# A change to a kernel

A Trainium2 kernel in raw Bass. Each change is traced through the code before it is run; then its result is given, and at the end why.

## The inputs

From the reference program:

~~~python
D_MODEL = 1024
BATCH = 1
SEQ = 256
DEPTH = 1
HEAD_DIM = 64
N_HEADS_A = 8
N_KV_A = 2
GQA_GROUP = N_HEADS_A // N_KV_A
N_HEADS_B = 8
WIDTH_A = N_HEADS_A * HEAD_DIM
WIDTH_B = N_HEADS_B * HEAD_DIM
KV_WIDTH_A = N_KV_A * HEAD_DIM
IN_WIDTH = WIDTH_A + 2 * KV_WIDTH_A + 3 * WIDTH_B
D_FF = 2816
CONV_WIDTH = 3
GRID_W = 64
ROPE_THETA = 10000.0
ROPE_AXIS_DIM = HEAD_DIM // 2
Q_BLOCK = 128
DIL_BLOCK = 64
DILATED_PATTERNS = ((128, 1), (512, 4), (2048, 16))
NORM_EPS = 1e-6
NEG_INF = -1e30
DEPTH_2 = 2
CTX_LEN = 256
ATT_HEADS = 8
ATT_HEAD_DIM = 64
ATT_QK_DIM = ATT_HEADS * 2 * ATT_HEAD_DIM
ATT_V_DIM = ATT_HEADS * 2 * ATT_HEAD_DIM
ROPE_BASE = 10000.0
ROPE_PAIRS = ATT_HEAD_DIM // 4
SSD_D_INNER = 2 * D_MODEL
SSD_HEAD_DIM = 64
SSD_HEADS = SSD_D_INNER // SSD_HEAD_DIM
SSD_GROUPS = 8
SSD_STATE = 128
SSD_CONV = 5
SSD_CHUNK = 128
SSD_CONV_DIM = SSD_D_INNER + 2 * SSD_GROUPS * SSD_STATE
D_FF_2 = 4 * D_MODEL
N_BRANCH = 2
N_MOD = 6
_drawn_inputs = setup_inputs
def setup_inputs(seed=0):
    out = dict(first_inputs(seed))
    for name, value in second_inputs(seed + 1).items():
        if name != "x":
            out[name + "_2"] = value
    return out
def setup_inputs(seed=0):
    import zlib
    import numpy as np
    out = dict(_drawn_inputs(seed))
    spreads = {}
    factors = {'conv_b': 4.52,
     'norm_mix_g_2': 4.553,
     'conv_b_2': 8.0,
     'ssd_d_2': 8.0,
     'ssd_norm_g_2': 7.683,
     'lambda_q1_2': 4.79,
     'lambda_k1_2': 8.0,
     'lambda_q2_2': 8.0,
     'lambda_k2_2': 8.0,
     'attn_subln_g_2': 8.0}
    for name, (base, spread) in spreads.items():
        noise = np.random.default_rng([zlib.crc32(name.encode()), seed]).standard_normal(out[name].shape)
        drawn = base * np.exp(spread * noise) if base else spread * noise
        out[name] = __import__('jax').numpy.asarray(drawn.astype(out[name].dtype))
    for name, factor in factors.items():
        out[name] = (out[name] * factor).astype(out[name].dtype)
    return out
~~~

## The kernel

This version passes the check below. Parts that the changes do not touch are left out, as marked.

~~~python
from contextlib import ExitStack, contextmanager
import numpy as np
import concourse.bass as bass
from concourse import mybir
F32 = mybir.dt.float32
F32R = mybir.dt.float32r
ALU = mybir.AluOpType
ACT = mybir.ActivationFunctionType
AX = mybir.AxisListType
P = 128
SEQ = 256
T = 2 * SEQ
# ... lines 13 to 15 left out
TT = T // P
HD = 64
# ... lines 18 to 23 left out
GROUPS = 8
GH = 4
GW = GH * HD
# ... lines 27 to 66 left out
class Counts:
    def __init__(self, eng):
        self.eng, self.n, self.i, self.per = eng, {}, None, {}
    def skip(self, sem, k=1):
        self.n[sem.name] = self.n.get(sem.name, 0) + k
    def value(self, sem):
        n = self.n.get(sem.name, 0)
        if self.i is not None and self.per.get(sem.name):
            return self.i * self.per[sem.name] + n
        return n
    def made(self, sem, k=1):
        self.skip(sem, k)
        return sem, k
    def need(self, sem, k=1):
        self.skip(sem, k)
        return sem, self.value(sem)
# ... lines 83 to 96 left out
def two_blocks(nc, a, const, out):
    with ExitStack() as ctx:
        def sb(name, shape):
            return ctx.enter_context(nc.sbuf_tensor(name, shape, F32))
        def sem(name):
            return ctx.enter_context(nc.semaphore(name))
        PS = ctx.enter_context(nc.psum_tensor("PS", [P, 8, 512], F32))
        n_const = const.shape[1]
        K = sb("constants", [P, n_const])
        AT, n_work = {}, 0
        with ExitStack() as plain:
            def work(name, *shape):
# ... lines 109 to 111 left out
                return plain.enter_context(nc.sbuf_tensor(name, [P, *shape], F32))
# ... lines 113 to 115 left out
            big1 = work("big1", 8192)
            big2 = work("big2", 8192)
            mid_v = work("mid_v", 4096)
            mid_o = work("mid_o", 4096)
            mid_a = work("mid_a", 4096)
        R = ctx.enter_context(nc.sbuf_tensor("rounded", [P, n_work], F32R))
        def view(buf, at, *dims):
            n = int(np.prod(dims))
            flat = buf[:, at:at + n]
            if len(dims) == 1:
                return flat
            if len(dims) == 2:
                return flat.rearrange("p (a b) -> p a b", a=dims[0])
            return flat.rearrange("p (a b c) -> p a b c", a=dims[0], b=dims[1])
        ident, heads, ones, turn1, turn2, t_gt, t_lt, t_le, t_ge = (
# ... lines 131 to 184 left out
        by_head = sb("by_head", [P, TT, 7 * SSD_HEADS])
        dt, dta, wst = (by_head[:, :, n * 64:(n + 1) * 64] for n in range(3))
        of_group = sb("of_group", [P, TT, 7, GH])
        edec = sb("edec", [P, TT, 192])
        rms = ctanh_b[:, :]
        xin = view(mid_o, 0, TT, D)
        const_loaded, tables_loaded, x_loaded, vec_loaded, small_loaded = map(
# ... lines 192 to 205 left out
        squares, mean_sq, rms_ready, scaled = map(sem, ("squares", "mean_sq", "rms_ready", "scaled"))
        vec_ready, lam_sum, lam_exp, cond_tanh, cond_ready, mods_ready = map(
            sem, ("vec_ready", "lam_sum", "lam_exp", "cond_tanh", "cond_ready", "mods_ready"))
        head_sq, head_ms, head_rms, head_normed, rot_ready, rot_done = map(
            sem, ("head_sq", "head_ms", "head_rms", "head_normed", "rot_ready", "rot_done"))
        s_ready, max_ready, p_ready, a_ready, t_ready, at_ready, o_ready, o_done = map(
            sem, ("s_ready", "max_ready", "p_ready", "a_ready", "t_ready", "at_ready", "o_ready", "o_done"))
        y_squared, y_summed, tok_rms, tok_scaled = map(sem, ("y_squared", "y_summed", "tok_rms", "tok_scaled"))
        conv_mid, taps_done, gate_act = map(sem, ("conv_mid", "taps_done", "gate_act"))
# ... lines 215 to 220 stand in the diff
        xw_ready, xd_ready, st_ready, hin_ready, y_ready, y_done = map(
            sem, ("xw_ready", "xd_ready", "st_ready", "hin_ready", "y_ready", "y_done"))
        split_ready = sem("split_ready")
        round_ready = sem("round_ready")
# ... lines 225 to 229 left out
        relu_ready, squared = map(sem, ("relu_ready", "squared"))
        gated, out_ready, stored = map(sem, ("gated", "out_ready", "stored"))
        slab_loaded, slab_freed, slab_used, first_slab, up_slabs = [], [], [], {}, []
        def part_of_slab(at, n, kt, width):
            return view(R, at[n % len(at)], kt, width)
        def lo_slab(s, kt, width):
            return view(R, AT["ring"] + s * SLAB, kt, width)
# ... lines 237 to 248 left out
        raw1 = view(big1, 0, 14, SEQ)
        sq1 = view(big2, 0, 14, SEQ)
        v1 = view(mid_v, 0, LT, 640)
        rot1 = view(big1, 14 * SEQ, 3, 2 * SEQ)
# ... lines 253 to 255 left out
        qT = [view(big1, 0, KT, T), view(big1, 0, KT, SEQ)]
        kT = view(big1, KT * T, KT, T)
        v2 = view(mid_v, 0, TT, D)
        rot2 = edec[:, :, :].rearrange("p t n -> p (t n)")[:, 0:2 * SEQ].rearrange("p (a b) -> p a b", a=2)
        mod_rows = rot2
        o2 = view(mid_o, 0, TT, D)
# ... lines 262 to 265 left out
        yg = view(big2, 0, TT, SSD_IN)
        junk = view(mid_v, 0, SSD_IN)
# ... lines 268 to 271 left out
        y_diag = view(K, 9 * P, TT, P)
        def slabs_at(*names):
            return [AT[name] + n * SLAB for name in names for n in range(2)]
        mix_at = [slabs_at("big2"), [AT["mid_a"] + SLAB, AT["big1"] + SLAB] + slabs_at("big2")]
        first_q = [slabs_at("mid_v"), [AT["mid_a"] + SLAB, AT["mid_a"]]]
        gate_at = [slabs_at("big2"), [AT["big1"] + 2 * SLAB, AT["big1"] + 3 * SLAB] + slabs_at("big2")]
        mlp_at = [slabs_at("mid_o"), slabs_at("mid_a") + [AT["mid_o"] + SLAB, AT["mid_o"]]]
        first_mlp = [[AT["big1"] + 2 * SLAB, AT["big1"] + 3 * SLAB], mlp_at[1][0:2]]
        out_sq = [view(big1, 0, KT, T), view(mid_v, SLAB, KT, SEQ)]
        h_hi, h_lo = view(R, AT["mid_o"], KT, T), view(R, AT["big2"] + KT * T, KT, T)
        def by_layer(name, tiles_n, at=0):
            return [view(R, AT[name] + at, tiles_n, T), view(R, AT[name] + at, tiles_n, SEQ)]
        att_hi, att_lo = by_layer("big1", KT), by_layer("big1", KT, KT * T)
        y_hi = by_layer("big1", YT)
        def y_lo(l, f):
            cols = T if l == 0 else SEQ
            return view(R, (AT["mid_v"] if f < KT else AT["mid_a"]) + f % KT * cols, cols)
        hs_hi, hs_lo = view(R, AT["mid_o"], KT, T), view(R, AT["hT"], KT, T)
        def half_hi(s):
            return AT["ring"] + s * SLAB + SLAB // 2
        def group_hi(s, q):
            return half_hi(s) if q < 2 else AT["xT"] + (q - 2) * SLAB
        back = [view(mid_o, 0, KT, T), view(mid_o, 0, KT, SEQ)]
        merged_hi, merged_lo = by_layer("hT", KT), by_layer("mid_o", KT)
        hm_hi = [view(R, AT["mid_v"], KT, T), view(R, AT["mid_v"], KT, SEQ)]
        hm_lo = view(R, AT["hT"], KT, T)
        ffn_hi, ffn_lo = view(R, AT["big1"], FFT, SEQ), view(R, AT["big2"] + 8 * SEQ, FFT, SEQ)
        up_at = slabs_at("mid_o") + [AT["mid_a"]]
        up_rest_at = [AT["mid_a"] + SLAB, AT["mid_v"] + SLAB, AT["big1"] + 3 * SLAB]
        down_at = slabs_at("mid_a", "mid_o")
        hid_hi, hid_lo = ([view(R, AT[big], YT, T), view(R, AT[big], HIDT, SEQ)] for big in ("big1", "big2"))
        chans = [[view(mid_a, 4 * T * (n ^ l), 4, T) for n in range(2)] for l in range(LAYERS)]
        at = 9 * P
        ctanh = [K[:, at:at + T], ctanh_b[:, :]]
        sz = [view(big1, 7168, TT, GW), view(K, at + 4 * SEQ, TT, GW)]
        xtok = view(big1, 0, TT, GW)
# ... lines 308 to 322 stand in the diff
            return range(TT) if l == 0 else range(LT)
        F_STATES = [2, 3, 0]
        B_STATES = [3, 2, 1]
        HF = {3: 0, 0: 1, 1: 2}
        HB = {2: 3, 1: 4, 0: 5}
        def units2(l):
            return [(h, q) for h in range(HEADS) for q in range(TT if l == 0 else LT)]
        UNITS1 = [(kind, hp, q) for kind in "AB" for hp in range(4) for q in range(LT)]
        EARLY, LATE = 12, 12
        def spread(units, first, count):
            at = {}
            for n in range(count):
                at[n * units // count] = first + n
# ... lines 336 to 339 left out
        def _(sp):
# ... lines 341 to 352 left out
            sp.dma_start(xin[:, LT:TT, :], a["ctx_2"][0].rearrange("(t p) d -> p t d", p=P)).then_inc(x_loaded, 16)
# ... lines 354 to 359 left out
            def load(parts, tiles_after):
                s = len(done) % SLOTS
                freed(len(done))
                for dst, src in parts(s):
                    sp.dma_start(dst, src).then_inc(slot_loaded[s], 16)
                booked((tile_ready, total[0] + tiles_after), len(parts(s)))
# ... lines 366 to 375 left out
            def slabs(n, kt, width, src, tiles_done, body=SLOTS, parts=None):
                parts = parts or (lambda s, j: [(slot(s, kt, width), src(j))])
                turns = n // body
                first = body if turns >= 3 else n
                for j in range(first):
                    load(lambda s: parts(s, j), tiles_done(j + 1))
                if turns >= 3:
                    slope = tiles_done(2 * body) - tiles_done(body)
                    s0 = len(done) - body
                    with sp.Fori(1, turns) as i:
                        for q in range(body):
                            s = (s0 + q) % SLOTS
                            sp.wait_ge(tile_ready, i * slope + (total[0] + tiles_done(body + q - SLOTS + 1) - slope))
                            for dst, part in parts(s, i * body + q):
                                sp.dma_start(dst, part).then_inc(slot_loaded[s], 16)
                    for j in range(body, body * turns):
                        booked((tile_ready, total[0] + tiles_done(j + 1)), len(parts(0, 0)))
                    for j in range(body * turns, n):
                        load(lambda s: parts(s, j), tiles_done(j + 1))
# ... lines 395 to 398 left out
            slabs(1, KT, 256, None, lambda j: 2 * j, parts=lambda s, j: [
# ... lines 400 to 484 left out
        def _(pe):
# ... lines 486 to 535 left out
            def to_features(n, rhs, cols, freed, kt=KT, width=256, halves=1, loads=1, body=None,
# ... lines 537 to 561 left out
                def side_by_side():
# ... lines 563 to 566 left out
                    parts = []
# ... lines 568 to 745 left out
            for l in range(LAYERS):
# ... lines 747 to 774 left out
                def outputs2(u):
                    h, q = units[u]
                    k0, nt = (0, TT) if q < LT else (LT, LT)
# ... lines 778 to 789 left out
                for u in range(n_u + 1):
                    if u + 2 < n_u:
                        scores2(u + 2)
                    if u < n_u:
                        turn_weights(u, TT if units[u][1] < LT else LT)
# ... lines 795 to 800 left out
                to_tokens(1, 64, TT, dve_freed)
# ... lines 802 to 807 left out
                def decay_sums(n):
# ... lines 809 to 813 left out
                    for m, lhs, r0, w in ((0, t_gt, 0, 32), (32, t_le, 0, 32), (64, t_lt, 32, 32), (96, t_ge, 32, 32),
                                          (128, ones, 0, 64)):
                        mm = pe.matmul(PS[:, 4 + t, m:m + w], lhs, dta[:, t, r0:r0 + w], start=True, stop=True)
# ... lines 817 to 820 left out
                ny = len(y_chunks(l))
                nz = ny // 2
# ... lines 823 to 826 left out
                def product(n, parts=range(2)):
# ... lines 828 to 830 left out
                    if parts[0] == 0:
# ... lines 832 to 837 left out
                    w_hi, w_lo = view(R, group_hi(s, q), KT, width), lo_slab(s, KT, width)
                    if n < 4:
                        m, cols = (P, q_cols) if n == 3 else (0, T)
                        for k in range(KT):
                            for w, x in ((w_hi, hs_hi), (w_hi, hs_lo), (w_lo, hs_hi)):
                                mm = pe.matmul(PS[:, b, 0:cols], w[:, k, m:m + P], x[:, k, 0:cols], start=(k == 0 and x is hs_hi and w is w_hi),
                                               stop=(k == KT - 1 and w is w_lo))
                    else:
                        for t in parts:
                            t0 = (2 * (n - 4) + t) * P
                            for k in range(KT):
                                for w, x in ((w_hi, hs_hi), (w_hi, hs_lo), (w_lo, hs_hi)):
                                    mm = pe.matmul(PS[:, b, t * GW:(t + 1) * GW], x[:, k, t0:t0 + P], w[:, k, :],
                                                   start=(k == 0 and x is hs_hi and w is w_hi),
                                                   stop=(k == KT - 1 and w is w_lo))
                    if n < 4 or parts[-1] == 1:
                        mm.then_inc(*c.made(tile_ready))
                def turn_group(p, first):
                    pe.wait_ge(*c.need(chan_ready, 2))
                    if not first:
# ... lines 858 to 865 left out
                    for t in range(TT):
                        mm = pe.transpose(PS[:, 5, t * P:(t + 1) * P], ch[:, 2, t * P:(t + 1) * P], ident)
                    mm.then_inc(*c.made(tok_turned))
                    pe.wait_ge(*c.need(chan_ready))
                    for t in range(ny):
                        mm = pe.matmul(PS[:, 6, t * P:(t + 1) * P], ch[:, 2, t * P:(t + 1) * P], ch[:, 3, t * P:(t + 1) * P],
# ... lines 872 to 883 stand in the diff
                    pe.wait_ge(*c.need(xw_ready, 6))
                    for n, t in enumerate(F_STATES + B_STATES):
                        mm = pe.matmul(PS[:, 3 + n // 2, (n % 2) * GW:(n % 2 + 1) * GW], btok[:, t, :], xw[:, n, :],
                                       start=True, stop=True)
                    mm.then_inc(*c.made(st_ready))
                def chunk(t, p):
                    pe.wait_ge(*c.need(m_ready))
                    if t == 0:
                        pe.wait_ge(*c.need(hin_ready, 2 * GH))
                    else:
                        pe.wait_ge(*c.need(y_done))
                    for r in range(GH):
                        pe.matmul(PS[:, 3 + t % 2, r * HD:(r + 1) * HD], ex[:, t % 2, r * P:(r + 1) * P],
                                  xtok[:, t, r * HD:(r + 1) * HD], start=True, stop=True)
                    for d, hs in enumerate((HF, HB)):
                        if t in hs:
                            mm = pe.matmul(PS[:, 5, d * GW:(d + 1) * GW], chans[l][p][:, 3, t * P:(t + 1) * P],
                                           hin[:, hs[t], :], start=True, stop=True)
                    mm.then_inc(*c.made(y_ready))
# ... lines 903 to 911 stand in the diff
                    chunk(0, p)
                    if ny > 2:
                        seg(2)
                    if products:
                        product(3)
                    if ny > 2:
                        chunk(1, p)
                        seg(3)
# ... lines 920 to 925 left out
                    chunk(ny - 1, p)
                    if products:
                        product(last, range(1, 2))
                        if next_one:
                            product(0)
                for n in range(4 + nz):
                    product(n)
# ... lines 933 to 939 stand in the diff
                with c.loop(GROUPS // 2 - 2, [(q, 2 * k) for q, k in counted]):
                    turn_of(1)
                    turn_of(0)
                turn_of(1)
                turn_of(0, next_one=False)
                def skip_gate(j, rows=range(KT)):
                    s, b = (s0 + j) % SLOTS, j % 3
                    if rows[0] == 0:
                        c.skip(slot_loaded[s], 16)
                        pe.wait_ge(*c.need(split_ready))
                        if j >= 3:
                            pe.wait_ge(*c.need(act_freed))
                        elif freed_before[j]:
                            pe.wait_ge(*c.need(dve_freed, freed_before[j]))
                    w_hi, w_lo = view(R, half_hi(s), KT, P), lo_slab(s, KT, P)
                    for k in rows:
                        for w, x in ((w_hi, hs_hi), (w_hi, hs_lo), (w_lo, hs_hi)):
                            mm = pe.matmul(PS[:, b, 0:q_cols], w[:, k, :], x[:, k, 0:q_cols],
                                           start=(k == 0 and x is hs_hi and w is w_hi), stop=(k == KT - 1 and w is w_lo))
                    if rows[-1] == KT - 1:
                        mm.then_inc(*c.made(tile_ready))
# ... lines 961 to 968 stand in the diff
                    chunk(0, 1)
                    seg(2)
                    skip_gate(3)
                    chunk(1, 1)
                    seg(3)
                    skip_gate(4)
                    chunk(2, 1)
                    skip_gate(5, range(KT // 2))
                    chunk(3, 1)
                    skip_gate(5, range(KT // 2, KT))
                else:
                    skip_gate(3)
                    chunk(0, 1)
                    skip_gate(4)
                    chunk(1, 1)
                    skip_gate(5)
                pe.wait_ge(*c.need(y_done))
                slab[0] += 4 * GROUPS + KT
                tile[0] += (4 + nz) * GROUPS + KT
                def turn_scaled(f):
# ... lines 989 to 991 left out
                    for t in range(ny):
# ... lines 993 to 995 left out
                pe.wait_ge(*c.need(tok_scaled, ny))
# ... lines 997 to 999 left out
                skip_gate(6)
                skip_gate(7)
# ... lines 1002 to 1006 left out
                to_features(4, lambda k: merged_hi[l][:, k, :], q_cols, dve_freed, rest=lambda k: merged_lo[l][:, k, :],
                            hi_at=gate_at[l], row_ready=rows(), aside=2, after=one_behind(out_sq[l], q_cols, first=2))
# ... lines 1009 to 1030 left out
        def _(act):
# ... lines 1032 to 1048 left out
            def root(cols):
                act.wait_ge(*c.need(mean_sq))
                act.activation(PS[:, 4, 0:cols], PS[:, 4, 0:cols], ACT.Sqrt, scale=1.0 / D, bias=eps[:, 0:1])\
# ... lines 1052 to 1057 left out
            def round_first(slabs, n, at):
                act.wait_ge(*slab_loaded[slabs[n]])
                act.activation(view(R, at[n], SLAB), ring[:, slabs[n] % SLOTS, :], ACT.Copy).then_inc(*c.made(round_ready))
            def unload(dst, cols, func=ACT.Copy, scale=1.0):
# ... lines 1062 to 1064 left out
                act.activation(dst, PS[:, b:b + 1, 0:cols], func, scale=scale).then_inc(*c.made(act_freed))
# ... lines 1066 to 1082 left out
            def turned_to(dst, n, gain=None, freed=turned_freed):
# ... lines 1084 to 1086 left out
                if gain is None:
                    act.activation(dst, PS[:, b, 0:n], ACT.Copy).then_inc(*c.made(freed))
                else:
                    act.activation(dst, PS[:, b, 0:n], ACT.Copy, scale=gain).then_inc(*c.made(freed))
# ... lines 1091 to 1100 left out
            for e, name in enumerate(("c_2", "c_ctx_2")):
                act.activation(craw[:, :, e], V[:, rows[name]:rows[name] + KT], ACT.Copy).then_inc(*c.made(act_step))
            act.wait_ge(*c.sofar(act_step))
            act.activation(ctan[:, :, :], craw[:, :, :], ACT.Tanh, scale=0.5).then_inc(*c.made(cond_tanh))
# ... lines 1105 to 1107 left out
            def unload_head(j):
# ... lines 1109 to 1112 left out
                act.activation(raw1[:, j, :], PS[:, b, 0:SEQ], ACT.Copy).then_inc(*c.made(act_freed))
            def head_roots(n):
                act.wait_ge(*c.need(head_ms))
                act.activation(sq1[:, 2 * n:2 * n + 2, :], PS[:, 4 + n % 4, :].rearrange("p (a b) -> p a b", a=2), ACT.Sqrt,
                               scale=1.0 / HD, bias=eps[:, 0:1]).then_inc(*c.made(head_rms))
# ... lines 1118 to 1142 left out
            def weightsT(u, n):
# ... lines 1144 to 1146 left out
                act.activation(amatT[:, u % 2, 0:n], PS[:, 6, 0:n], ACT.Copy).then_inc(*c.made(at_ready))
# ... lines 1148 to 1174 left out
            for k in range(KT):
                act.wait_ge(*c.need(scaled))
                act.activation(hm_hi[1][:, k, :], PS[:, 5 + k % 3, 0:SEQ], ACT.Copy).then_inc(*c.made(hi_ready))
# ... lines 1178 to 1200 left out
            for l in range(LAYERS):
                halves = 2 if l == 0 else 1
                q_cols = halves * SEQ
                ny = len(y_chunks(l))
# ... lines 1205 to 1284 left out
                act.activation(stat[:, 224:224 + ny * HEADS], stat[:, 192:192 + ny * HEADS], ACT.Sqrt, scale=1.0 / P,
# ... lines 1286 to 1289 left out
                c.skip(tok_scaled, ny)
                passed(TT)
                c.skip(dve_freed, TT)
# ... lines 1293 to 1295 left out
                def round_of_group(g, q):
                    s, words = (s0 + q) % SLOTS, SLAB // 2 if q < 2 else SLAB
                    loaded, at = slab_loaded[s0 + q]
                    act.wait_ge(loaded, g * (32 if q == 2 else 16) + at)
                    act.activation(view(R, group_hi(s, q), words), ring[:, s, 0:words], ACT.Copy).then_inc(*c.made(round_ready))
# ... lines 1301 to 1303 left out
                act.activation(dtx[2][:, :, :], dtx[1][:, :, :], ACT.Exp, scale=-1.0).then_inc(*c.made(dt_exp))
                for k in range(KT // 2):
                    act.activation(hs_hi[:, k, :], hT[:, k, :], ACT.Copy).then_inc(*c.made(hi_ready))
                act.wait_ge(*c.need(dt_one))
                act.activation(dtx[4][:, :, :], dtx[3][:, :, :], ACT.Ln).then_inc(*c.made(dt_ln))
                for k in range(KT // 2, KT):
                    act.activation(hs_hi[:, k, :], hT[:, k, :], ACT.Copy).then_inc(*c.made(hi_ready))
                act.wait_ge(*c.sofar(put_aside))
                for q in range(2):
                    round_of_group(0, q)
                for t in range(TT):
                    if t == TT - 1:
                        round_of_group(0, 2)
# ... lines 1317 to 1328 left out
                nz = ny // 2
# ... lines 1330 to 1334 left out
                def middle(g, p, j):
                    act.wait_ge(*c.need(tile_ready))
                    st, off = (2, j) if j < 2 else (1, 16 + 8 * (j - 2))
                    cols = cols_of(j)
                    act.activation(chans[l][p][:, j, 0:cols], PS[:, j % 3, 0:cols], ACT.Identity, scale=V[:, bass.ds(g * st + (cw + 64 + off), 1)],
                                   bias=V[:, bass.ds(g * st + (cb + off), 1)]).then_inc(*c.made(conv_mid))
                def tanh_of(p, j):
                    cols = cols_of(j)
                    act.wait_ge(*c.need(dve_freed))
                    _, used = c.need(chan_ready)
                    if c.i is not None or used > 0:
                        act.wait_ge(chan_ready, used)
                    act.activation(ctanh[j % 2][:, 0:cols], chans[l][p][:, j, 0:cols], ACT.Tanh).then_inc(*c.made(conv_tanh))
                def gate_of_z(p, b):
                    act.wait_ge(*c.need(tile_ready))
                    act.activation(sz[p][:, 2 * b:2 * b + 2, :], PS[:, (4 + b) % 3, :].rearrange("p (t n) -> p t n", t=2), ACT.Tanh,
                                   scale=0.5).then_inc(*c.made(z_tanh))
                def to_tok(first):
                    if not first:
                        act.wait_ge(*c.need(xd_ready, ny))
                    for n in range(2):
                        act.wait_ge(*c.need(tok_turned))
                        act.activation(xtok[:, 2 * n:2 * n + 2, :], PS[:, 3 + n, :].rearrange("p (t n) -> p t n", t=2), ACT.Copy)\
                            .then_inc(*c.made(tok_ready))
                    act.wait_ge(*c.need(tok_turned))
                    act.activation(btok[:, :, :], PS[:, 5, :].rearrange("p (t n) -> p t n", t=TT), ACT.Copy)\
                        .then_inc(*c.made(tok_ready))
# ... lines 1362 to 1367 stand in the diff
                        act.wait_ge(*c.sofar(act_step))
                        act.wait_ge(*c.sofar(done))
                        act.activation(squares_out, yg[:, t, bass.ds(g * GW, GW)], ACT.Square,
                                       accum_out=stat[:, bass.ds(g + (128 + t * GROUPS), 1)]).then_inc(*c.made(done))
                g0 = first_slab["gs", l]
                def round_of_gate(j):
                    s = (g0 + j) % SLOTS
                    act.wait_ge(*slab_loaded[g0 + j])
                    act.activation(view(R, half_hi(s), SLAB // 2), ring[:, s, 0:SLAB // 2], ACT.Copy).then_inc(*c.made(round_ready))
                def skip_gate(j):
                    act.wait_ge(*c.need(tile_ready))
                    act.activation(gs[:, j, 0:q_cols], PS[:, j % 3, 0:q_cols], ACT.Tanh, scale=0.5).then_inc(*c.made(act_freed))
                def turn_of(g, p, last=None, first=False):
# ... lines 1381 to 1404 stand in the diff
                        tanh_of(1 - p, 2)
                    tanh_of(1 - p, 3)
                    if after:
                        round_of_group(g + 1, 2)
                    else:
                        round_of_gate(2)
                    gate_of_z(1 - p, nz - 1)
                    c.skip(dve_freed, nz)
                    if after:
# ... lines 1414 to 1436 stand in the diff
                    middle(0, 0, j)
                    tanh_of(0, j)
                    if j == 2:
                        for q in range(2):
                            round_of_group(1, q)
                round_of_group(1, 2)
                for b in range(nz):
# ... lines 1444 to 1449 stand in the diff
                    turn_of(g, 1 - g % 2, g - 2)
                last_turn()
                act.activation(spare[:, 0:1], eps[:, 0:1], ACT.Sqrt)
                squares_of(GROUPS - 1, y_squared)
                c.skip(chan_ready, 2)
                c.skip(xd_ready, ny)
                tile[0] += (4 + nz) * GROUPS + KT
                act.wait_ge(*c.need(y_summed))
                act.activation(stat[:, 160:160 + ny], stat[:, 168:168 + ny], ACT.Sqrt, scale=1.0 / SSD_IN, bias=eps[:, 0:1])\
                    .then_inc(*c.made(tok_rms))
                c.skip(tok_scaled, ny)
# ... lines 1461 to 1467 left out
                for j in range(5, KT):
                    skip_gate(j)
# ... lines 1470 to 1473 left out
                for k in range(KT):
# ... lines 1475 to 1477 left out
                    act.activation(merged_hi[l][:, k, :], back[l][:, k, :], ACT.Copy).then_inc(*c.made(hi_ready))
# ... lines 1479 to 1498 left out
                def square(n):
# ... lines 1500 to 1504 left out
                    act.activation(hid_hi[l][:, n:n + 1, :], PS[:, b:b + 1, 0:q_cols], ACT.Copy).then_inc(*c.made(hi_ready))
# ... lines 1506 to 1534 left out
            for b in range(2):
                for t in range(LT):
# ... lines 1537 to 1539 left out
                    act.activation(res[:, t, 512 * b:512 * (b + 1)], PS[:, bk, :], ACT.Copy).then_inc(*c.made(out_ready))
# ... lines 1541 to 1543 left out
        def _(dve):
# ... lines 1545 to 1556 left out
            def bc_mid(ap, n):
                return ap.unsqueeze(1).broadcast_to([P, n, ap.shape[1]])
# ... lines 1559 to 1592 left out
            def rest_of(lo, x, hi):
                dve.wait_ge(*c.need(hi_ready))
                dve.tensor_tensor(lo, x, hi, ALU.subtract).then_inc(*c.made(lo_ready))
# ... lines 1596 to 1770 left out
            for l in range(LAYERS):
                halves = 2 if l == 0 else 1
                q_cols = halves * SEQ
                ny = len(y_chunks(l))
# ... lines 1775 to 1864 left out
                dve.tensor_tensor(dta[:, :, :], dt[:, :, :], bc_mid(neg_a[:, l, :], TT), ALU.mult).then_inc(*c.made(dta_ready))
# ... lines 1866 to 1878 left out
                dve.wait_ge(*c.need(dec_exp, TT))
# ... lines 1880 to 1883 left out
                nz = ny // 2
                cw = rows["conv_w_2"] + l * 160
                def heads_of(buf, t, c0, g, n=HD):
                    return buf[:, t, bass.ds(g * GH + c0, GH)].unsqueeze(2).broadcast_to([P, GH, n])
                def per_head(ap):
                    return ap.rearrange("p (r n) -> p r n", r=GH)
                def taps(g, p, j):
# ... lines 1891 to 1896 left out
                    for n, d in enumerate((-2, -1, 1, 2)):
# ... lines 1898 to 1918 left out
                def masks():
                    dve.wait_ge(*c.need(cb_ready))
                    cbp = PS[:, 6, 0:ny * P].rearrange("p (t l) -> p t l", t=ny)
                    step(dve.tensor_tensor(cb_lo[:, 0:ny, :], cbp, bc_mid(t_le, ny), ALU.mult))
                    dve.tensor_tensor(cb_up[:, 0:ny, :], cbp, bc_mid(t_ge, ny), ALU.mult).then_inc(*c.made(cb_masked))
                    settle(cb_masked)
                def weights(g, t):
                    dve.wait_ge(*c.need(dtu_ready))
                    for r in range(GH):
                        m = dt_up[:, t % 2, r * P:(r + 1) * P]
                        step(dve.scalar_tensor_tensor(out=m, in0=cb_lo[:, t, :], scalar=dt[:, t, g * GH + r:g * GH + r + 1], in1=m,
# ... lines 1930 to 1933 left out
                def starts(g):
                    dve.wait_ge(*c.need(st_ready))
                    st = [PS[:, 3 + n // 2, (n % 2) * GW:(n % 2 + 1) * GW] for n in range(6)]
                    for d in range(2):
                        step(dve.tensor_copy(hin[:, 3 * d, :], st[3 * d]))
                    for n in range(1, 3):
                        settle()
                        for d, order in enumerate((F_STATES, B_STATES)):
                            for r in range(GH):
                                e, m = 128 + 32 * d + g * GH + r, slice(r * HD, (r + 1) * HD)
                                ins = dve.scalar_tensor_tensor(out=hin[:, 3 * d + n, m], in0=hin[:, 3 * d + n - 1, m],
                                                               scalar=edec[:, order[n], e:e + 1], in1=st[3 * d + n][:, m],
                                                               op0=ALU.mult, op1=ALU.add)
                                if n == 2:
                                    ins.then_inc(*c.made(hin_ready))
                                else:
                                    step(ins)
                def outputs(g, p, t):
                    dve.wait_ge(*c.need(y_ready))
                    dve.wait_ge(*c.need(xd_ready))
                    step(dve.tensor_tensor(ys, PS[:, 3 + t % 2, 0:GW], xd[:, t % 2, :], ALU.add))
                    for d, hs in enumerate((HF, HB)):
                        if t in hs:
                            settle()
                            for r in range(GH):
                                e, m = 32 + 64 * d + g * GH + r, slice(r * HD, (r + 1) * HD)
                                step(dve.scalar_tensor_tensor(out=ys[:, m], in0=PS[:, 5, d * GW + r * HD:d * GW + (r + 1) * HD],
# ... lines 1961 to 1963 left out
                    dve.scalar_tensor_tensor(out=yg[:, t, bass.ds(g * GW, GW)], in0=ys, scalar=0.5, in1=sz[p][:, t, :],
                                             op0=ALU.mult, op1=ALU.mult).then_inc(*c.made(y_done))
                    settle(y_done)
                def turn_of(g, p, products=True):
                    nxt = g + 1
                    masks()
                    if products:
                        taps(nxt, 1 - p, 0)
# ... lines 1972 to 1979 stand in the diff
                    if products:
                        silu(1 - p, 1)
                        taps(nxt, 1 - p, 2)
                    if ny > 2:
# ... lines 1984 to 1996 left out
                    else:
                        if products:
                            taps(nxt, 1 - p, 3)
                        outputs(g, p, 1)
                        if products:
# ... lines 2002 to 2007 stand in the diff
                for b in range(nz):
                    gate_of_z(0, b)
                for g in range(GROUPS - 1):
                    turn_of(g, g % 2)
                turn_of(GROUPS - 1, 1, products=False)
                tile[0] += (4 + nz) * GROUPS
                dve.wait_ge(*c.need(y_squared, ny))
                dve.reduce_sum(stat[:, 168:168 + ny], stat[:, 128:128 + ny * GROUPS].rearrange("p (t g) -> p t g", t=ny), AX.X)\
                    .then_inc(*c.made(y_summed))
                dve.wait_ge(*c.need(tok_rms))
                step(dve.reciprocal(stat[:, 192:192 + ny], stat[:, 160:160 + ny]))
                settle()
                for t in range(ny):
# ... lines 2021 to 2048 left out
                def rest_of_mlp(k):
                    dve.wait_ge(*c.need(hi_ready, halves))
                    for e in range(halves):
                        r = slice(e * SEQ, (e + 1) * SEQ)
                        dve.scalar_tensor_tensor(out=hm_lo[:, k, r], in0=PS[:, 5 + k % 3, r], scalar=mod[:, 24 + k, e:e + 1],
                                                 in1=hm_hi[l][:, k, r], op0=ALU.add, op1=ALU.subtract)\
# ... lines 2055 to 2061 left out
                def rest_of_hidden(n, b):
                    dve.wait_ge(*c.need(hi_ready))
                    dve.tensor_tensor(hid_lo[l][:, n, :], PS[:, b, 0:q_cols], hid_hi[l][:, n, :], ALU.subtract)\
# ... lines 2065 to 2085 left out
        def _(pool):
# ... lines 2087 to 2092 left out
            def bc_mid(ap, n):
                return ap.unsqueeze(1).broadcast_to([P, n, ap.shape[1]])
            def heads_of(t, kind, n):
                return of_group[:, t, kind, :].unsqueeze(2).broadcast_to([P, GH, n])
            def per_head(ap):
                return ap.rearrange("p (r n) -> p r n", r=GH)
            for l in range(LAYERS):
                for n, name in enumerate(("lambda_q1_2", "lambda_k1_2", "lambda_q2_2", "lambda_k2_2")):
                    pool.dma_start(lam_in[:, l, n, :], a[name][l:l + 1, :].broadcast_to([P, HD])).then_inc(small_loaded, 16)
                for n, name in enumerate(("dt_bias_f_2", "dt_bias_b_2", "a_log_f_2", "a_log_b_2", "ssd_d_2")):
# ... lines 2103 to 2107 left out
            def rest_in_place(s, hi_at, lo_at, size):
                raw, hi, lo = ring[:, s, :], view(R, hi_at, size), view(R, lo_at, size)
                for r in in_pieces(size):
                    ins = pool.tensor_tensor(lo[:, r], raw[:, r], hi[:, r], ALU.subtract)
                ins.then_inc(*c.made(split_ready))
            def rests(slabs, at, body=SLOTS, size=SLAB, lo_at=None):
                with c.loop(len(slabs) // body, [(round_ready, body), (split_ready, body)]):
                    for q in range(body):
                        s = slabs[q] % SLOTS
                        pool.wait_ge(*c.need(round_ready))
                        lo = lo_at[q] if lo_at else AT["ring"] + s * SLAB
                        rest_in_place(s, at[q % len(at)], lo, size)
            def split(slabs, hi_at):
                def one(q, i, slope, free_slope):
# ... lines 2122 to 2127 left out
                    raw, hi = ring[:, s, :], view(R, hi_at[n % 2], SLAB)
# ... lines 2129 to 2132 left out
                    rest_in_place(s, hi_at[n % 2], AT["ring"] + s * SLAB, SLAB)
# ... lines 2134 to 2144 left out
            def first_rests(slabs, at):
                for n, hi_at in enumerate(at):
                    pool.wait_ge(*c.need(round_ready))
                    rest_in_place(slabs[n] % SLOTS, hi_at, AT["ring"] + slabs[n] % SLOTS * SLAB, SLAB)
# ... lines 2149 to 2152 left out
            for l in range(LAYERS):
                ny = len(y_chunks(l))
# ... lines 2155 to 2171 left out
                def rest_of_group(q):
                    s, words = (s0 + q) % SLOTS, SLAB // 2 if q < 2 else SLAB
                    pool.wait_ge(*c.need(round_ready))
                    rest_in_place(s, group_hi(s, q), AT["ring"] + s * SLAB, words)
# ... lines 2176 to 2181 left out
                def rest_of_gate(j):
                    s = (s0 + j) % SLOTS
                    pool.wait_ge(*c.need(round_ready))
                    rest_in_place(s, half_hi(s), AT["ring"] + s * SLAB, SLAB // 2)
                def group(g, first=False):
                    nxt, after = g + 1 < GROUPS, g + 2 < GROUPS
                    pool.tensor_copy(of_group[:, :, :, :].rearrange("p t k r -> p (t k) r"),
# ... lines 2189 to 2201 stand in the diff
                        pool.tensor_tensor(per_head(dt_up[:, t % 2, :]), bc_mid(cb_up[:, t, :], GH), heads_of(t, 1, P),
                                           ALU.mult).then_inc(*c.made(dtu_ready))
                    def skip_of(t):
                        if t >= 2:
                            pool.wait_ge(*c.need(y_done))
# ... lines 2207 to 2214 stand in the diff
                        rest_of_gate(2)
                    pool.wait_ge(*c.need(tok_ready, 3))
                    for n, t in enumerate(F_STATES + B_STATES):
                        pool.tensor_tensor(per_head(xw[:, n, :]), per_head(xtok[:, t, :]), heads_of(t, 4 + n // 3, HD),
                                           ALU.mult).then_inc(*c.made(xw_ready))
# ... lines 2220 to 2227 stand in the diff
                        rest_of_group(3)
                    else:
                        rest_of_gate(3)
                    for t in range(2):
# ... lines 2232 to 2235 left out
                        if t + 2 < ny:
# ... lines 2237 to 2239 left out
                        if t + 2 < ny:
                            skip_of(t + 2)
                    if not nxt:
                        for j in range(6, KT):
                            rest_of_gate(j)
                    c.skip(m_ready, 2)
                    c.skip(y_done, 2)
# ... lines 2247 to 2253 stand in the diff
                    split_slabs.extend([s0, s0 + 1])
                    split(range(s0 + 2, s0 + 4), gate_at[l])
                    split(range(s0 + 4, s0 + KT), gate_at[l])
                    split(range(s0 + KT, s0 + KT + 4), gate_at[l])
# ... lines 2258 to 2293 left out
~~~

## The check

Each version is built for the chip and then run in the instruction-level simulator with its race detector on. The run must end, and the outputs must be finite and agree with the reference within bounds. A version can fail by a data race, a semaphore race, a deadlock, NaN or inf, wrong values, a read of memory that it has not written, or a refusal by the build. The simulator fills memory that was never written with NaN and refuses most reads of bytes that still belong to an earlier tile.

## Change 1, to the kernel above

~~~diff
--- before.py
+++ after.py
@@ -215,6 +215,7 @@
         dt_abs, dt_exp, dt_one, dt_ln, dta_ready, dec_ready, dec_exp = map(
             sem, ("dt_abs", "dt_exp", "dt_one", "dt_ln", "dta_ready", "dec_ready", "dec_exp"))
         conv_tanh, chan_ready, z_tanh = map(sem, ("conv_tanh", "chan_ready", "z_tanh"))
+        dta_rounded, dta_split = map(sem, ("dta_rounded", "dta_split"))
         tok_turned, tok_ready, cb_ready, cb_masked, seg_in, seg_ready, e_ready, dtu_ready, m_ready = map(
             sem, ("tok_turned", "tok_ready", "cb_ready", "cb_masked", "seg_in", "seg_ready", "e_ready",
                   "dtu_ready", "m_ready"))
@@ -308,15 +309,15 @@
         btok = view(big1, 1024, TT, P)
         cb_lo = view(big1, 1536, TT, P)
         cb_up = view(big1, 2048, TT, P)
-        seg_f = view(big1, 2560, 2, GH, P)
-        seg_b = view(big1, 3584, 2, GH, P)
+        seg_parts = [[view(R, AT["big1"] + 2560 + (2 * d + n) * GH * P, GH * P) for n in range(2)] for d in range(2)]
+        dta_hi, dta_lo = view(R, AT["mid_v"] + 3328, TT, 64), view(R, AT["big1"] + 5632, TT, 64)
+        dta_parts = [view(mid_v, 3328, TT, 64), view(big1, 5632, TT, 64)]
+        tri = [view(R, AT["big1"] + 5888 + n * P, P) for n in range(2)]
         ex = view(big1, 4608, 2, GH * P)
-        dt_lo = view(big1, 5632, GH, P)
         dt_up = view(big1, 6144, 2, GH * P)
         xw = view(mid_v, 0, 6, GW)
         hin = view(mid_v, 1536, 6, GW)
         ys = view(mid_v, 3072, GW)
-        yi = view(mid_v, 3328, GW)
         xd = view(mid_v, 3584, 2, GW)
         dtx = [view(big2, KT * T + n * 256, TT, 2 * SSD_HEADS) for n in range(6)]
         def y_chunks(l):
@@ -872,12 +873,13 @@
                                        start=True, stop=True)
                     mm.then_inc(*c.made(cb_ready))
                 def seg(t):
-                    pe.wait_ge(*c.need(seg_in, 2))
+                    pe.wait_ge(*c.need(seg_in, 4 * GH))
                     if t == 1:
                         pe.wait_ge(*c.need(cb_masked))
-                    for lhs, rhs in ((t_gt, seg_f), (t_lt, seg_b)):
-                        mm = pe.matmul(PS[:, 7 - t % 2, :], lhs, rhs[:, t % 2, :, :].rearrange("p r l -> p (r l)"),
-                                       start=lhs is t_gt, stop=lhs is t_lt)
+                    for lhs, parts in zip(tri, seg_parts):
+                        for part in parts:
+                            mm = pe.matmul(PS[:, 7 - t % 2, :], lhs, part, start=part is seg_parts[0][0],
+                                           stop=part is seg_parts[1][1])
                     mm.then_inc(*c.made(seg_ready))
                 def states():
                     pe.wait_ge(*c.need(tok_ready, 3))
@@ -903,9 +905,9 @@
                 def turn_of(p, products=True, first=False, next_one=True):
                     turn_group(p, first)
                     seg(0)
-                    seg(1)
                     if products:
                         product(1)
+                    seg(1)
                     states()
                     if products:
                         product(2)
@@ -933,7 +935,7 @@
                 product(0)
                 turn_of(0, first=True)
                 counted = [(tile_ready, 4 + nz), (dve_freed, 4 + nz), (chan_ready, 4), (tok_turned, 3),
-                           (cb_ready, 1), (seg_in, 2 * ny), (cb_masked, 1), (seg_ready, ny), (tok_ready, 3),
+                           (cb_ready, 1), (seg_in, 4 * GH * ny), (cb_masked, 1), (seg_ready, ny), (tok_ready, 3),
                            (xw_ready, 6), (st_ready, 1), (m_ready, ny), (hin_ready, 2 * GH), (y_done, ny),
                            (y_ready, ny), (split_ready, 4)]
                 counted += [(slot_loaded[(s0 + q) % SLOTS], 32 if q == 2 else 16) for q in range(4)]
@@ -961,8 +963,8 @@
                 turn_group(1, False)
                 skip_gate(0)
                 seg(0)
+                skip_gate(1)
                 seg(1)
-                skip_gate(1)
                 states()
                 skip_gate(2)
                 if ny > 2:
@@ -1362,6 +1364,13 @@
                 def decays(t):
                     act.wait_ge(*c.need(seg_ready))
                     act.activation(PS[:, 7 - t % 2, :], PS[:, 7 - t % 2, :], ACT.Exp).then_inc(*c.made(e_ready))
+                def segments(g, t):
+                    for d, mask in enumerate((t_le, t_ge)):
+                        for r in range(GH):
+                            h = 32 * d + g * GH + r
+                            for n in range(2):
+                                act.activation(seg_parts[d][n][:, r * P:(r + 1) * P], mask, ACT.Copy,
+                                               scale=dta_parts[n][:, t, h:h + 1]).then_inc(*c.made(seg_in))
                 def squares_of(g, done=act_step):
                     for t in range(ny):
                         act.wait_ge(*c.need(y_done))
@@ -1381,24 +1390,32 @@
                     after = g + 1 < GROUPS
                     to_tok(first)
                     decays(0)
+                    segments(g - 1, 1)
+                    tanh_of(1 - p, 0)
+                    middle(g, 1 - p, 1)
                     decays(1)
-                    tanh_of(1 - p, 0)
+                    round_of_group(g, 3)
+                    if ny > 2:
+                        segments(g - 1, 2)
+                    else:
+                        segments(g, 0)
                     if not first:
                         squares_of(last)
-                    middle(g, 1 - p, 1)
-                    round_of_group(g, 3)
                     middle(g, 1 - p, 2)
                     for q in range(2):
                         if after:
                             round_of_group(g + 1, q)
                         else:
                             round_of_gate(q)
+                    if ny > 2:
+                        decays(2)
                     tanh_of(1 - p, 1)
                     if ny > 2:
-                        decays(2)
+                        segments(g - 1, 3)
                         tanh_of(1 - p, 2)
                         middle(g, 1 - p, 3)
                         decays(3)
+                        segments(g, 0)
                         gate_of_z(1 - p, 0)
                     else:
                         middle(g, 1 - p, 3)
@@ -1414,23 +1431,30 @@
                         middle(g + 1, p, 0)
                 def last_turn():
                     to_tok(False)
+                    round_of_gate(3)
                     decays(0)
-                    decays(1)
-                    round_of_gate(3)
-                    squares_of(GROUPS - 2)
+                    segments(GROUPS - 1, 1)
                     skip_gate(0)
                     round_of_gate(4)
                     skip_gate(1)
+                    decays(1)
+                    if ny > 2:
+                        segments(GROUPS - 1, 2)
+                    squares_of(GROUPS - 2)
                     round_of_gate(5)
                     skip_gate(2)
                     if ny > 2:
                         decays(2)
+                        segments(GROUPS - 1, 3)
                     skip_gate(3)
                     round_of_gate(6)
                     if ny > 2:
                         decays(3)
                     skip_gate(4)
                     round_of_gate(7)
+                act.activation(dta_hi, dta, ACT.Copy).then_inc(*c.made(dta_rounded))
+                for n, t in enumerate((t_gt, t_lt)):
+                    act.activation(tri[n], t, ACT.Copy).then_inc(*c.made(dta_rounded))
                 round_of_group(0, 3)
                 act.wait_ge(*c.sofar(half_aside[0]))
                 for j in range(4):
@@ -1444,6 +1468,8 @@
                     gate_of_z(0, b)
                 c.skip(dve_freed, nz)
                 act.wait_ge(*c.sofar(half_aside[1]))
+                act.wait_ge(*c.need(dta_split))
+                segments(0, 0)
                 middle(1, 1, 0)
                 turn_of(1, 0, first=True)
                 for g in range(2, GROUPS):
@@ -1972,8 +1998,8 @@
                     weights(g, 0)
                     if products:
                         silu(1 - p, 0)
+                    starts(g)
                     weights(g, 1)
-                    starts(g)
                     if products:
                         taps(nxt, 1 - p, 1)
                     outputs(g, p, 0)
@@ -2002,6 +2028,8 @@
                             silu(1 - p, 2)
                             silu(1 - p, 3)
                             gate_of_z(1 - p, 0)
+                dve.wait_ge(*c.need(dta_rounded, 3))
+                dve.tensor_tensor(dta_lo, dta, dta_hi, ALU.subtract).then_inc(*c.made(dta_split))
                 for j in range(4):
                     taps(0, 0, j)
                     silu(0, j)
@@ -2189,13 +2217,6 @@
                                      by_head[:, :, :].rearrange("p t (k n) -> p (t k) n", k=7)[:, :, bass.ds(g * GH, GH)])\
                         .then_inc(*c.made(pool_step))
                     pool.wait_ge(*c.sofar(pool_step))
-                    def seg(t):
-                        if t >= 2 or not first:
-                            pool.wait_ge(*c.need(seg_ready))
-                        pool.tensor_tensor(seg_f[:, t % 2, :, :], bc_mid(t_le, GH), heads_of(t, 2, P), ALU.mult)\
-                            .then_inc(*c.made(seg_in))
-                        pool.tensor_tensor(seg_b[:, t % 2, :, :], bc_mid(t_ge, GH), heads_of(t, 3, P), ALU.mult)\
-                            .then_inc(*c.made(seg_in))
                     def dtu(t):
                         if t >= 2:
                             pool.wait_ge(*c.need(m_ready))
@@ -2207,8 +2228,6 @@
                         pool.tensor_tensor(per_head(xd[:, t % 2, :]), per_head(xtok[:, t, :]),
                                            heads_of(t, 6, HD),
                                            ALU.mult).then_inc(*c.made(xd_ready))
-                    seg(0)
-                    seg(1)
                     if nxt:
                         rest_of_group(2)
                     else:
@@ -2220,8 +2239,6 @@
                     pool.wait_ge(*c.need(cb_masked))
                     dtu(0)
                     dtu(1)
-                    for t in range(2, ny):
-                        seg(t)
                     skip_of(0)
                     skip_of(1)
                     if nxt:
@@ -2247,7 +2264,6 @@
                     pool.wait_ge(*c.sofar(xd_ready))
                 for g in range(GROUPS):
                     group(g, first=g == 0)
-                c.skip(seg_ready, 2)
                 s0 = first_slab["ssd_o", l]
                 if l == 0:
                     first_rests(range(s0, s0 + 2), gate_at[l])
~~~

### Trace

1. The diff, hunk by hunk.
- New semaphores `dta_rounded`, `dta_split`.
- `seg_f`, `seg_b`, `dt_lo`, `yi` go. New views of the F32R tensor `R`: `seg_parts` (big1 words 2560 to 4608, four of 512), `dta_hi` (mid_v 3328 to 3584), `dta_lo` (big1 5632 to 5888), `tri` (big1 5888 to 6144). `dta_parts` are F32 views of `mid_v` and `big1` over the `dta_hi`/`dta_lo` bytes.
- PE `seg`: waits `seg_in` by 16, four matmuls into bank `7 - t % 2`, operands from `R`.
- PE `turn_of`: `seg(1)` after `product(1)`.
- PE loop count for `seg_in`: `4 * GH * ny`.
- PE last turn: `skip_gate(1)` before `seg(1)`.
- ACT `segments(g, t)`: 16 Copy activations into `seg_parts`, pointer scale from `dta_parts`.
- ACT `turn_of` and `last_turn`: reordered, `segments` inserted.
- ACT preamble: writes `dta_hi`, `tri`; waits `dta_split`; `segments(0, 0)`.
- DVE: `starts` before `weights(g, 1)`; writes `dta_lo`.
- POOL: `seg` and its `seg_ready` waits removed.

2. Shapes and space. `4 * GH * P` = 2048 words from 2560 ends at 4608, where `ex` starts. `dta_lo` and `tri` fill the 512 words of `dt_lo` up to `dt_up` at 6144. `dta` is `[P, 4, 64]`, matching `dta_hi`. Index `h = 32 * d + g * 4 + r` peaks at 32 + 28 + 3 = 63. No allocation grows.

3. Counts of `seg_in`. Each `segments` makes 2 × 4 × 2 = 16. With ny = 4: the preamble makes (0,0); `turn_of(g)` for g = 1..7 makes (g-1,1), (g-1,2), (g-1,3), (g,0); `last_turn` makes (7,1..3). Total 1 + 28 + 3 = 32 = 8 × 4 calls, as PE consumes. With ny = 2: 1 + 14 + 1 = 16. The counts agree. PE waits at multiples of 16. Can a later increment stand in? The next `segments` follows `decays`, which waits `seg_ready` from that very `seg`, so no increment beyond the awaited 16 exists before the wait passes.

4. `seg_parts` is now single-buffered. Does ACT overwrite it while PE reads? `segments(g-1, 1)` follows `decays(0)`, whose `act.wait_ge(*c.need(seg_ready))` is met by the last matmul of `seg(0)`; the Trainium skill, "TensorE: Matmul & The Clock Gate", states that matmuls complete in program order. Likewise (g-1,2) follows `decays(1)`, (g-1,3) follows `decays(2)`, (g,0) follows `decays(3)`, or `decays(1)` for ny = 2. `last_turn` keeps the pattern. The wait in each preceding `decays` closes this.

5. Bank reuse. `seg(2)` writes bank 7 after `chunk(0)`, which waits `m_ready`; the `weights` lines that read the bank are left out. `seg(0)` of the next group follows `chunk(ny - 1)`. `seg(1)` still waits `cb_masked` for bank 6. The removed POOL waits only guarded `seg_f`/`seg_b`.

6. Deadlock, first trip, ny = 4. PE: `turn_group`, `seg(0)`, `product(1)`, `seg(1)`, `states`, `product(2)`, `chunk(0)`, `seg(2)`, `product(3)`, `chunk(1)`, `seg(3)`. ACT: `to_tok`, `decays(0)`, `segments`, `tanh_of(0)`, `middle(1)`, `decays(1)`, round 3, `segments`, `middle(2)`, rounds 0 and 1 of the next group, `decays(2)`, `tanh_of(1)`, `segments`. `product(1)` reuses bank 1 and needs slab 1, rounded a turn earlier. DVE `starts` needs `states`, which needs `seg(1)` and `xw_ready`; both depend on earlier ACT, POOL and DVE work, `masks` included. `decays(2)` needs `chunk(0)`, which needs `weights(g, 0)` and `starts`, neither behind `tanh_of(1)`. `tanh_of(1)` needs `taps(nxt, 1)`, after `weights(g, 1)`, which needs `decays(1)`, already issued. `seg(3)` needs `segments(g-1, 3)` after `tanh_of(1)`; no cycle. POOL `rest_of_group(3)` gets its `round_ready` after `decays(1)`, and follows `dtu(0)`, `dtu(1)`. In the last turn `round_of_gate(3)` moves earlier; the `round_ready` order is unchanged. No cycle appears.

7. `squares_of(last)` moves later but keeps its `y_done` waits; in `last_turn` it waits on the previous group's outputs. This closes at once.

8. `dta_hi` written by ACT from `dta`. ACT earlier reads the decay sums, which PE forms from `dta`; those waits are left out, but `dta_ready` precedes them by data flow. The bytes at mid_v 3328 last held `v2`, and big1 5632 to 6144 held `att_lo` (big1 4096 to 8192 in layer 0, 2048 to 4096 in layer 1). The waits `half_aside[0]` and `half_aside[1]` come after the new `tri` writes, while `put_aside` is waited earlier. What these semaphores guard is left out; `half_aside` stands before writes to `chans` in `mid_a`, so it plausibly guards that buffer. The consumer of `att_lo` and its order are left out too. This stays open as a possible race.

9. Does anything overwrite the new persistent data inside the group loop? `ys` covers mid_v 3072 to 3328, `xd` starts at 3584, `junk` ends at 2048. The line that defines `squares_out` is left out. The removed `dt_lo` and `yi` have no printed use; the `weights` in `in1=m` works in `dt_up`. Nothing printed touches these words.

10. `tri` read by PE. ACT increments `dta_rounded` three times, DVE waits for 3, increments `dta_split`, ACT waits it, then makes `seg_in`, which PE waits. The chain orders `tri`, `dta_hi` and `dta_lo` before all their readers, including ACT's own scale reads of `dta_hi`.

11. Who writes the bytes under the name that is read? `dta_hi` and `dta_lo` are written through `R` (`view(R, AT["mid_v"] + 3328, ...)`). `segments` reads the scale through `dta_parts`, views of the tensors `mid_v` and `big1`. The plain tensors are allocated in the `plain` stack, which closes before `R` is allocated over the same space, so `R` and `big1` are distinct tensors on shared bytes. The last writer of big1 5632 to 5888 is `dve.tensor_tensor(dta_lo, ...)` under the name `rounded`; no instruction rewrites those bytes as `big1` afterwards. The first activation of `segments(0, 0)`, n = 0, reads `dta_parts[0][:, 0, 0:1]` as `mid_v`, bytes last written as `R`. The check states that the simulator refuses most reads of bytes that still belong to an earlier tile.

12. Does the passing code cross names the same way? `rest_in_place` reads `ring` after a DMA into `ring`, writes `R`, and PE reads `R`. `rest_of` reads `hi` through `R`. `round_of_group` reads `ring` and writes `R`. In `rest_in_place` the pieces are read as `ring` while others are written as `R`, each piece before its own overwrite. Every printed read uses the name of the last writer. `dta_parts` is the sole read under the other name, and it happens on every schedule in layer 0.

13. Legality. ACT writing F32R by Copy and DVE subtracting into F32R exist already; F32R matmuls of 512 columns fit a bank. Copy with a pointer scale exists in `turned_to`. Values: hi plus lo times 0/1 masks reproduces `dta` closely.

14. Weighing. Counts, reuse and ordering close; the race of step 8 is only possible. The cross-name read of step 11 is met on every schedule at the first `segments(0, 0)`. The forecast is a refused read of bytes that belong to `R`.

Verdict before the run: it reads memory that it has not written, or goes out of bounds (chance of passing: 36 in 100).

### Result

The version read memory that it had not written, or went out of bounds.

~~~text
RuntimeError: Attempt to read data for sbuf tensor mid_v (id: 12) accessed memory that's potentially conflicting with
  - rounded (line 121, 
~~~

## Trying a fix

Step 11 found this: `segments(0, 0)` reads `dta_parts[0]` as `mid_v`, whose words from 3328 ACT last wrote as `rounded` through `dta_hi`. The `big1` view over `dta_lo` repeats the slip. The message is cut after `rounded`, line 121. Both scales need float32 sources under their writers' names.

~~~diff
--- before.py
+++ after.py
@@ -311,6 +311,6 @@
         cb_up = view(big1, 2048, TT, P)
         seg_parts = [[view(R, AT["big1"] + 2560 + (2 * d + n) * GH * P, GH * P) for n in range(2)] for d in range(2)]
-        dta_hi, dta_lo = view(R, AT["mid_v"] + 3328, TT, 64), view(R, AT["big1"] + 5632, TT, 64)
-        dta_parts = [view(mid_v, 3328, TT, 64), view(big1, 5632, TT, 64)]
+        dta_hi, dta_lo = view(R, AT["mid_v"] + 3328, TT, 64), view(big1, 5632, TT, 64)
+        dta_parts = [dta, dta_lo]
         tri = [view(R, AT["big1"] + 5888 + n * P, P) for n in range(2)]
         ex = view(big1, 4608, 2, GH * P)
~~~

The high part scales the mask by `dta`, and the write into `seg_parts` rounds it, giving `dta_hi` wherever the mask is one. The remainder is now written and read as `big1`. No count or space changes, and `dta_split` still orders the remainder. The high part rests on both Copy writes rounding alike. Left-out guards of `mid_v` and `big1`, or a wait cycle among the reordered turns, could still fail, so passing is likely but not sure. Chance of passing: 66 in 100.

The patched version passed the check.

The pass confirms that the cross-name scale reads were the fault shown and that the reordered turns finish without a race; the patched version was not run on a chip. The patch removes both refused reads and keeps the whole change, with no extra order. It only quiets the check: by the printed code the values that reach `seg_parts` are the same as before the patch, and the refused reads were already ordered after their writes. `dta_hi` now serves only the subtraction, and the high part relies on the write into `seg_parts` for rounding. Neither view replacement was tested alone.

## Why change 1 failed

The rule comes from the check: most reads through one tensor are refused while their bytes belong to another. Before the change Pool wrote `seg_f` and `seg_b` as `big1` and PE read them as `big1`, with factors from `of_group`, so writer and reader shared a name.

By the printed code, only the checker objects to this read: both views are meant to cover the same 4-byte words (the lines that fill `AT` are left out), and `dta_rounded` then `dta_split` order the writes before the read (not run on a chip).

The trace in hindsight. Step 11 decided it.

Step 8 is false in "2048 to 4096 in layer 1": `by_layer("big1", KT, KT * T)` offsets both layers by 4096, so `att_lo` covers 4096 to 6144 there and also underlies `tri`.

The possible race of step 8: the patched version keeps the `tri` and `dta_hi` writes and their waits unchanged, and the simulator found no race. Its pass also bears out steps 3, 4 and 6, in the simulator only.

Steps 5, 6, 8 and 9 rested partly on left-out lines; step 8 guessed what `half_aside` guards.

To carry over. Where a kernel lays two tensors over the same SBUF bytes (an F32R tensor over F32 ones) and a change adds views, check for each new read, pointer scalars included, that the last write of those bytes went through the same tensor.
